# A change to a kernel

A Trainium2 kernel in raw Bass. Each change is traced through the code before it is run; then its result is given, and at the end why.

## The inputs

From the reference program:

~~~python
D_MODEL = 1024
BATCH = 1
SEQ = 256
DEPTH = 2
HEAD_DIM = 64
N_ATTN_HEADS = 8
N_KV_HEADS = 2
GQA_GROUP = N_ATTN_HEADS // N_KV_HEADS
ATTN_WIDTH = N_ATTN_HEADS * HEAD_DIM
KV_WIDTH = N_KV_HEADS * HEAD_DIM
ROPE_DIM = HEAD_DIM // 4
ROPE_THETA = 500000.0
DILATED_PATTERNS = ((128, 1), (512, 4), (2048, 16))
ATTN_BLOCK = 128
SSM_HEAD_DIM = 64
SSM_HEADS = 16
SSM_INNER = SSM_HEADS * SSM_HEAD_DIM
SSM_GROUPS = 2
D_STATE = 128
CONV_WIDTH = 4
CHUNK = 128
CONV_CH = SSM_INNER + 2 * SSM_GROUPS * D_STATE
MIX_WIDTH = ATTN_WIDTH + SSM_INNER
Q_END = ATTN_WIDTH
K_END = Q_END + KV_WIDTH
V_END = K_END + KV_WIDTH
Z_END = V_END + SSM_INNER
XBC_END = Z_END + CONV_CH
IN_PROJ = XBC_END + SSM_HEADS
FFN_HIDDEN = ((8 * D_MODEL + 3 * 256 - 1) // (3 * 256)) * 256
EPS = 1e-5
DEPTH_2 = 4
N_HEADS = D_MODEL // HEAD_DIM
D_FF = 2816
NORM_EPS = 1e-6
N_MIXERS = 3
REL_BUCKETS = 32
REL_MAX_DIST = 1024
QBLK = 128
A_KV_HEADS = 2
A_WINDOW = 128
B_KV_GROUPS = 4
CMP_LEN = 32
def setup_inputs(seed=0):
    out = dict(first_inputs(seed))
    for name, value in second_inputs(seed + 1).items():
        if name != "x":
            out[name + "_2"] = value
    return out
def setup_inputs(seed=0):
    import zlib
    import numpy as np
    out = dict(_drawn_inputs(seed))
    spreads = {}
    factors = {}
    for name, (base, spread) in spreads.items():
        noise = np.random.default_rng([zlib.crc32(name.encode()), seed]).standard_normal(out[name].shape)
        drawn = base * np.exp(spread * noise) if base else spread * noise
        out[name] = __import__('jax').numpy.asarray(drawn.astype(out[name].dtype))
    for name, factor in factors.items():
        out[name] = (out[name] * factor).astype(out[name].dtype)
    return out
~~~

## The kernel

This version passes the check below. Parts that the changes do not touch are left out, as marked.

~~~python
import math
from contextlib import ExitStack
import numpy as np
import concourse.bass as bass
from concourse import mybir
F32 = mybir.dt.float32
F32R = mybir.dt.float32r
I32 = mybir.dt.int32
ALU = mybir.AluOpType
ACT = mybir.ActivationFunctionType
AX_X = mybir.AxisListType.X
P = 128
SEQ = 256
NT = SEQ // P
D = 1024
# ... lines 16 to 32 left out
NH = 16
EPS2 = 1e-6
BG = 4
CMP_LEN, CMP_STRIDE, CMP_HIDDEN = 32, 16, 256
# ... lines 37 to 40 left out
SLOT = 2048
SMALL = 807
SLOT_B = 1024
CC = {}
# ... lines 45 to 95 left out
    def __init__(self, kind, block=0, layer=0, half=0, j=0):
        self.kind, self.block, self.layer, self.half, self.j = kind, block, layer, half, j
def plan_stages():
    st = []
    for l in range(2):
        st.append(Stage("hybrid", layer=l))
# ... lines 102 to 108 left out
KINDS = {
    "hybrid": (14, 20, 4, 4),
    "A": (5, 9, 8, 8),
# ... lines 112 to 123 stand in the diff
    for k, s in enumerate(stages):
        s.k = k
        s.a0, s.b0, s.unit0, s.pair0, s.proj0 = a, b, units, pairs, proj
        s.gain0, s.dup0, s.out0, s.pre, s.post, s.narrow = gains, dups, outs, pre, post, narrow
        s.ffn_no, s.mix_no = b // FT, mixers
        mixers += s.kind in KINDS
        narrow += s.kind in ("hybrid", "B")
        outs += s.kind != "final"
        pre += s.kind != "final"
        post += s.kind in ("A", "B", "C") or (s.kind == "ffn" and s.block == 2)
# ... lines 134 to 138 left out
        else:
            n = KINDS[s.kind]
            proj, a, units, pairs = proj + n[0] - (4 if s.kind == "B" else 0), a + n[1], units + n[2], pairs + n[3]
            gains += s.kind != "hybrid"
            dups += DUPS[s.kind]
    A_TOTAL, B_TOTAL = a, b
    ctx = ExitStack()
    with ctx:
# ... lines 147 to 150 left out
        x = sb("x", [P, NT, D])
# ... lines 152 to 154 left out
        oT_hi, oT_lo = sb("oT_hi", [P, 12, SEQ], F32R), sb("oT_lo", [P, 12, SEQ], F32R)
        raw_a = sb("raw_a", [P, 2, SLOT])
        hi_a, lo_a = sb("hi_a", [P, 2, SLOT], F32R), sb("lo_a", [P, 2, SLOT], F32R)
        raw_b = sb("raw_b", [P, 2, SLOT_B])
        hi_b, lo_b = sb("hi_b", [P, 2, SLOT_B], F32R), sb("lo_b", [P, 2, SLOT_B], F32R)
        b_hi3, b_lo3 = (v[:, 0:4, :].rearrange("p k t -> p (k t)") for v in (oT_hi, oT_lo))
        h_hi3, h_lo3 = oT_hi[:, 4, :], oT_lo[:, 4, :]
# ... lines 162 to 165 left out
        arena = sb("arena", [P, 18432])
        def C(name, rows=P):
            lo, hi = CC[name]
            if lo >= KEPT_COLS:
                return setup_const[0:rows, lo - KEPT_COLS:hi - KEPT_COLS]
            return const[0:rows, lo:hi]
        ident = C("ident")
# ... lines 173 to 177 left out
        def ar(at, width):
            assert at + width <= 18432
            return arena[:, at:at + width]
# ... lines 181 to 184 left out
        kT2 = ar(11264, 2048).rearrange("p (u t) -> p u t", u=8)
        v2 = ar(13312, 2048).rearrange("p (t d) -> p t d", t=NT)
        probs = [ar(at, 768).rearrange("p (h c) -> p h c", h=2) for at in (15360, 16128, 6144)]
# ... lines 188 to 195 left out
        w2dup = ar(14336, 512).rearrange("p (m e d) -> p m e d", m=2, e=2)
        kcd = ar(16384, 128).rearrange("p (g h n) -> p g h n", g=BG, h=2)
        vcb = ar(14336, 512).rearrange("p (g e d) -> p g e d", g=BG, e=2)
# ... lines 199 to 204 stand in the diff
        hidr = ar(7168, 1024)
        cmp_cols = ar(15360, 512).rearrange("p (e t) -> p e t", e=2)
        pc = ar(16896, 1024)
# ... lines 208 to 213 left out
        mTs = [ar(at, 2048).rearrange("p (h l) -> p h l", h=SSM_HEADS) for at in (2048, 11264)]
# ... lines 215 to 246 left out
        dtb, alog, dskip = (sm(32).rearrange("p (l h) -> p l h", l=2) for _ in range(3))
# ... lines 248 to 256 left out
        acc = ctx.enter_context(nc.psum_tensor("acc", [P, 4, 512], F32))
# ... lines 258 to 262 left out
        a_hi, a_lo, a_used = sem("a_hi"), sem("a_lo"), sem("a_used")
# ... lines 264 to 268 left out
        out_done, post_sq, post_part, post_sum = sem("out_done"), sem("post_sq"), sem("post_part"), sem("post_sum")
# ... lines 270 to 275 left out
        k_dup, k_dup2 = sem("k_dup"), sem("k_dup2")
        narrow_out, narrow_turned = sem("narrow_out"), sem("narrow_turned")
        score_ready, soft_ready, exp_ready, rden_ready, prob_ready = sem("score_ready"), sem("soft_ready"), sem("exp_ready"), sem("rden_ready"), sem("prob_ready")
# ... lines 279 to 290 left out
        z_ready, z_hi, z_lo = sem("z_ready"), sem("z_hi"), sem("z_lo")
# ... lines 292 to 299 left out
        scratch = nc.dram_tensor("bias_rows", (NH, 640), F32).ap()
        spread = nc.dram_tensor("bias_spread", (NH, P, 640), F32).ap()
        def slot_sources(s, i):
            w_in = {"hybrid": "w_in", "A": "a_w_in_2", "B": "b_w_in_2", "C": "c_w_in_2"}[s.kind]
            w_out = {"hybrid": "w_out", "A": "a_w_out_2", "B": "b_w_out_2", "C": "c_w_out_2"}[s.kind]
            l = s.layer if s.kind == "hybrid" else s.j if s.kind == "A" else 0
            n_proj = KINDS[s.kind][0]
            n_all = KINDS[s.kind][1]
            n_out = OUT_SLOTS[s.kind]
            if s.kind == "B" and B_SLOTS[min(i, 14)][0] == "w1":
                m, half = B_SLOTS[i][1] // 2, B_SLOTS[i][1] % 2
                src = T["b_cmp_w1_2"][0, m].rearrange("(k p) n -> p k n", p=P)[:, half * 8:half * 8 + 8, :]
                return [(k0, 256, src[:, k0:k0 + 4, :]) for k0 in (0, 4)]
            if i < n_proj:
                c0, width = proj_columns(s, i)
                src = T[w_in][l].rearrange("(k p) n -> p k n", p=P)[:, :, c0:c0 + width]
                return [(k0, width, src[:, k0:k0 + 4, :]) for k0 in (0, 4)]
            r = 2 * (i - (n_all - n_out))
            src = T[w_out][l].rearrange("(k p) n -> p k n", p=P)
            return [(4 * e, 256, src[:, r + e, :].rearrange("p (k n) -> p k n", k=4)) for e in range(2)]
        def proj_columns(s, i):
            if s.kind == "hybrid":
# ... lines 322 to 324 left out
            if s.kind == "B":
                kind, r = B_SLOTS[i]
                first = {"c": 1024, "q": 0, "k": 1536, "v": 1792, "g": 2560, "w1": 0}[kind]
                return first + (512 if kind in "kv" else 256) * r, 48 if kind == "g" else 256
            if s.kind == "A":
                return 256 * (0, 4, 1, 2, 3)[i], 256
            if s.kind == "C":
# ... lines 332 to 338 stand in the diff
            return buf[:, n % 2, :].rearrange("p (k n) -> p k n", k=8)
        def stage_slot(n):
            for s in stages:
                if s.kind != "final" and s.a0 <= n < s.a0 + (FT if s.kind == "ffn" else KINDS[s.kind][1]):
                    return s, n - s.a0
            return None, 0
        def hi_slot_a(act, n, width=256, par=None):
            par = n % 2 if par is None else par
            act.wait_ge(a_full[par], fills(n, par, 32))
            if not isinstance(n, int) or n >= 2:
                act.wait_ge(a_used, n - 1)
            nc.scalar.activation(a_view(hi_a, par)[:, :, 0:width], a_view(raw_a, par)[:, :, 0:width],
# ... lines 351 to 355 left out
        def lo_slot_a(dve, n, width=256, par=None):
            par = n % 2 if par is None else par
            dve.wait_ge(a_hi, n + 1)
            nc.vector.tensor_tensor(a_view(lo_a, par)[:, :, 0:width], a_view(raw_a, par)[:, :, 0:width],
                                    a_view(hi_a, par)[:, :, 0:width].bitcast(F32), ALU.subtract).then_inc(a_lo, 1)
# ... lines 361 to 365 left out
        def lo_slot_b(dve, m, par, tail=False):
            dve.wait_ge(b_hi, m + 1)
            hi, lo = (b_hi3, b_lo3) if tail else (hi_b[:, par, :], lo_b[:, par, :])
            nc.vector.tensor_tensor(lo, raw_b[:, par, :], hi.bitcast(F32), ALU.subtract).then_inc(b_lo, 1)
        def ahead_a(split, eng, n):
            s, i = stage_slot(n)
            if s is not None:
# ... lines 373 to 425 left out
        def pre_pe(pe, s, tiles=range(NT)):
# ... lines 427 to 452 left out
        def square_x(act, s, t):
            wait_x(act, s, t, 1)
            act.drain()
            nc.scalar.activation(junk, x[:, t, :], ACT.Square, scale=D ** -0.5, accum_out=ssx[:, t:t + 1]).then_inc(sq_act, 1)
            if after_final(s):
                act.wait_ge(xg_ready, 2 * t + 2)
                act.drain()
                nc.scalar.activation(junk, xn[:, t, :], ACT.Square, scale=D ** -0.5, accum_out=ssxg[:, t:t + 1]).then_inc(final_sq, 1)
# ... lines 461 to 501 left out
        def wait_out(eng, s, t, c):
            if 2 * t + c < 3:
                eng.wait_ge(out_done, 3 * s.out0 + 2 * t + c + 1)
            elif s.kind == "ffn":
                eng.wait_ge(b_used, s.b0 + FT)
            else:
                eng.wait_ge(a_used, s.a0 + KINDS[s.kind][1])
# ... lines 509 to 546 left out
        def first_products(pe, s, target, w_hi, w_lo):
            for part in range(3):
                if part == 1:
                    pe.wait_ge(a_lo, s.a0 + 1)
# ... lines 551 to 562 left out
        def first_tile_pe(pe, s):
# ... lines 564 to 578 left out
            pe.wait_ge(a_lo, s.a0 + 1)
# ... lines 580 to 585 left out
            low_x(1).then_inc(a_used, 1)
# ... lines 587 to 591 left out
        def ffn_in_pe(pe, s, n, m, pa, pm, second=False):
# ... lines 593 to 597 left out
            for e in range(2):
                for kt in range(KT):
                    nc.tensor.matmul(banks[:, e, :], w_hi[:, kt, e * P:(e + 1) * P], xT[:, :, kt, :], start=(kt == 0), stop=False)
                if e == 0:
                    pe.wait_ge(a_lo, n + 1)
# ... lines 603 to 608 left out
            mm.then_inc(a_used, 1)
        def last_in_pe(pe, s):
# ... lines 611 to 614 left out
            for e in range(2):
# ... lines 616 to 619 left out
                if e == 0:
                    pe.wait_ge(a_lo, n + 1)
                for kt in range(KT):
                    mm = nc.tensor.matmul(o, w_lo[:, kt, half], xT_hi[:, kt, :], start=False, stop=(kt == KT - 1))
                mm.then_inc(a_used if e else gate_done, 1)
        def down_pe(lhs_hi, lhs_lo, w_hi, w_lo, start, stop):
            for t in range(NT):
                for c in range(2):
# ... lines 628 to 630 left out
                    if stop and 2 * t + c < 3:
                        mm.then_inc(out_done, 1)
# ... lines 633 to 649 left out
        def ffn_last_pe(pe, s):
            tiles = ((h_hi[:, 1, :], h_lo[:, 1, :], hi_b[:, 1, :], lo_b[:, 1, :]),
                     (h_hi[:, 0, :], h_lo[:, 0, :], hi_b[:, 0, :], lo_b[:, 0, :]), (h_hi3, h_lo3, b_hi3, b_lo3))
            def bank_pe(j, t, c):
                l_hi, l_lo, r_hi, r_lo = tiles[j]
                w = slice(c * 512, (c + 1) * 512)
                for i, (l, r) in enumerate(((l_hi, r_hi), (l_hi, r_lo), (l_lo, r_hi))):
                    mm = nc.tensor.matmul(acc[:, 2 * t + c, :], l[:, t * P:(t + 1) * P], r[:, w], start=False, stop=(j == 2 and i == 2))
                return mm
# ... lines 659 to 666 left out
            for c in range(2):
                bank_pe(2, 0, c).then_inc(out_done, 1)
            for j in range(3):
                mm = bank_pe(j, 1, 0)
            mm.then_inc(out_done, 1)
            for j in range(3):
                bank_pe(j, 1, 1).then_inc(b_used, 1)
        def ffn_tile_act(act, n, m, pa, pm, tail, ffn_no):
            act.wait_ge(a_used, n + 1)
# ... lines 676 to 689 left out
        def first_tile_act(act, s):
            n, m = s.a0, s.b0
            act.wait_ge(a_used, n + 1)
# ... lines 693 to 704 left out
        def first_tile_dve(dve, s):
# ... lines 706 to 716 left out
            nc.vector.tensor_tensor(h_lo[:, 0, :], gu[:, 1, 0:256], h_hi[:, 0, :].bitcast(F32), ALU.subtract).then_inc(hid_lo, 1)
# ... lines 718 to 748 left out
        def ffn_last_dve(dve, n, m, ffn_no, more_a):
# ... lines 750 to 752 left out
            dve.wait_ge(a_used, n + 1)
# ... lines 754 to 758 left out
            nc.vector.tensor_tensor(h_lo3, hh32[:, 1, :], h_hi3.bitcast(F32), ALU.subtract).then_inc(hid_lo, 1)
# ... lines 760 to 781 left out
        def ffn_sync(sp, s):
# ... lines 783 to 790 left out
            def tile(n, m, j, pa, pm):
                dst = a_view(raw_a, pa)
                if not isinstance(n, int) or n >= 2:
                    sp.wait_ge(a_lo, n - 1)
# ... lines 795 to 819 left out
        def mixer_sync(sp, s):
# ... lines 821 to 825 left out
            for i in range(KINDS[s.kind][1]):
                n = s.a0 + i
                if s.k == 0 and i == 1:
                    for dst, src in late_loads():
                        sp.dma_start(dst, src).then_inc(late_loaded, 16)
                if s.kind == "B":
                    copies_B(sp, s, i)
                if n >= 2:
                    sp.wait_ge(a_lo, n - 1)
                for k0, width, src in slot_sources(s, i):
                    sp.dma_start(a_view(raw_a, n)[:, k0:k0 + 4, 0:width], src).then_inc(a_full[n % 2], 16)
# ... lines 837 to 841 left out
        def proj_pe(pe, s, i):
# ... lines 843 to 854 left out
            if i == 0:
                pe.wait_ge(a_hi, n + 1)
                first_products(pe, s, lambda e, part: (bank[:, e * 256:(e + 1) * 256], e == 0, e == 1), w_hi, w_lo).then_inc(a_used, 1)
# ... lines 858 to 860 left out
            for low in range(2):
                if low:
                    pe.wait_ge(a_lo, n + 1)
                for j, job in enumerate(jobs):
# ... lines 865 to 883 left out
            mm.then_inc(a_used, 1)
        def proj_done(eng, p):
            eng.wait_ge(proj_out[p % 2], p // 2 + 1)
        def evacuate(eng, s, i, copy):
            n, p = s.a0 + i, proj_no(s, i)
            eng.wait_ge(a_used, n + 1)
            copy(gu[:, p % 2, :]).then_inc(proj_out[p % 2], 1)
        def scaled(out, bank, rows=slice(0, P)):
            n = out.shape[1]
            return nc.vector.tensor_tensor(out, bank.rearrange("p (u t) -> p u t", u=n),
                                           rb[rows, :].unsqueeze(1).broadcast_to([out.shape[0], n, SEQ]), ALU.mult)
        def by_token(out, bank, func=ACT.Copy, factor=None):
            for t in range(NT):
                ins = nc.scalar.activation(out[:, t, :], bank[:, t, :], func, scale=(rstdx if factor is None else factor)[:, t:t + 1])
            return ins
        def out_ready(pe, s, k):
            if s.kind == "hybrid" and k >= 4:
# ... lines 901 to 926 stand in the diff
                return w, 0, kT1[:, g, :], (v1, g * HD, g * HD), C("dilated").unsqueeze(1).broadcast_to([P, 2, 384])
            if s.kind == "A":
                g = 2 * w // 8
                return w, 0, kT2[:, g, :], (v2, g * HD, g * HD), bias[:, 2 * w:2 * w + 2, :]
            if s.kind == "B":
                u, br = w // 2, w % 2
                g = 2 * u // 4
                return u, br, kT2[:, 4 * br + g, :], (v2b, 256 * br + g * HD, 256 * br + g * HD), bias[:, 2 * u:2 * u + 2, :]
            return w, 0, kT2[:, w, :], (v2, 2 * w * HD, (2 * w + 1) * HD), bias[:, 2 * w:2 * w + 2, :]
        def n_units(s):
            return KINDS[s.kind][2]
        def soft_max_dve(dve, s, k):
# ... lines 939 to 941 left out
            for t, (c0, c1) in enumerate(((0, 128), (128, 384))):
                ins = nc.vector.tensor_reduce(n4[:, :, t:t + 1], prob[:, :, c0:c1], AX_X, ALU.max, negate=True)
            if s.kind == "A":
# ... lines 945 to 951 left out
        def rden_dve(dve, s, w):
# ... lines 953 to 955 left out
            if s.kind == "A":
# ... lines 957 to 959 left out
            if s.kind == "B":
# ... lines 961 to 982 left out
        def dup_keys(act, kt, tiles):
            for c in tiles:
                src, dst = (slice(0, 64), slice(64, 128)) if c % 2 == 0 else (slice(64, 128), slice(0, 64))
                act.dma_start(kt[dst, c, :], kt[src, c, :]).then_inc(k_dup, 16)
        def half_keys(kt, c, bank):
            low, high = slice(0, 64), slice(64, 128)
            nc.vector.tensor_tensor(kt[low, c, :], bank[low, 0:256], rb[low, :], ALU.mult)
            return nc.vector.tensor_tensor(kt[high, c + 1, :], bank[high, 0:256], rb[high, :], ALU.mult)
# ... lines 991 to 1002 left out
        def evac_C(i):
            r = i // 3
            def qk(bank):
                return scaled((qT2, kT2)[i % 3][:, 2 * r:2 * r + 2, :], bank)
# ... lines 1007 to 1009 left out
        def scored(s, p):
            if s.kind == "hybrid":
                return (p - 8) // 2 if p in (8, 10, 12, 14) else None
            if s.kind == "B":
                return p - 26 if 26 <= p < 42 else None
            w = p - 5 if s.kind == "A" else 2 * (p // 6) + p % 2 if p % 6 > 3 else -1
            return w if 0 <= w < n_units(s) else None
        def unit_slots(s, w):
            r = w // 2
            if s.kind == "hybrid":
                return (), (1,)
            if s.kind == "B":
                return (B_SLOTS.index(("q", w // 4)), B_SLOTS.index(("k", w % 2))), (13, 14)
            if s.kind == "A":
# ... lines 1024 to 1026 left out
        def score_banks(s, w):
            late = w > last_early(s)
            if s.kind == "hybrid":
                return acc[:, 0, :], acc[:, 1, :]
            return (gu[:, 0, :], gu[:, 1, :]) if late else (acc[:, 2 * (w % 2), :], acc[:, 2 * (w % 2) + 1, :])
        def last_early(s):
            return {"A": 4, "B": 5}.get(s.kind, n_units(s) - 1)
        def woven_scores_pe(pe, s, w):
            g = s.unit0 + w
            u, _, kt, _, _ = unit(s, w)
            for i in unit_slots(s, w)[0]:
                proj_done(pe, proj_no(s, i))
            if DUPS[s.kind] and w == 0:
                pe.wait_ge(k_dup, 16 * (s.dup0 + DUPS[s.kind]))
# ... lines 1041 to 1047 stand in the diff
                    pe.wait_ge(soft_ready, g)
            elif w > last_early(s):
                proj_done(pe, proj_no(s, KINDS[s.kind][0] - 2))
                proj_done(pe, proj_no(s, KINDS[s.kind][0] - 1))
# ... lines 1052 to 1054 left out
            q = qT1 if s.kind == "hybrid" else qT2
            for t in (1, 0):
                for hh in range(2):
                    r = slice(64 * hh, 64 * hh + 64)
# ... lines 1059 to 1061 left out
        def woven_turn_pe(pe, s, w):
# ... lines 1063 to 1066 left out
            if s.kind == "B":
# ... lines 1068 to 1079 left out
        def woven_values_pe(pe, s, w):
            g = s.unit0 + w
            pair = (w - 1, w) if s.kind == "B" else (w,)
# ... lines 1083 to 1085 left out
            for j in pair:
                v, probs_t = unit(s, j)[3][0], probT[:, (s.unit0 + j) % 2, :]
                for t in range(NT):
                    for hh in range(2):
                        c, r = unit(s, j)[3][1 + hh], slice(64 * hh, 64 * hh + 64)
# ... lines 1091 to 1114 left out
        def narrow_proj_pe(pe, s, i):
# ... lines 1116 to 1118 left out
            pe.wait_ge(a_lo, n + 1)
            proj_done(pe, p - 2)
            for e in range(2):
# ... lines 1122 to 1128 left out
                if e == 1:
                    mm.then_inc(a_used, 1)
                end_pe(pe, s, 2 * i + e)
        def narrow_copy_act(act, s, i, staged):
            width = slot_words(s, i)
            act.wait_ge(a_used, s.a0 + i + 1)
# ... lines 1135 to 1148 left out
        def woven_proj_pe(pe, s, i):
# ... lines 1150 to 1154 left out
            for e in range(2):
# ... lines 1156 to 1166 left out
                if e == 0:
                    pe.wait_ge(a_lo, n + 1)
# ... lines 1169 to 1173 left out
                if e == 1:
                    mm.then_inc(a_used, 1)
                end_pe(pe, s, 2 * i + e)
        def woven_out_pe(pe, s, r):
# ... lines 1178 to 1183 left out
            pe.wait_ge(a_lo, n + 1)
# ... lines 1185 to 1190 left out
        def out_slice_pe(pe, s, r, e, p):
            n = s.a0 + KINDS[s.kind][0] + r
            k = 2 * r + e
            for t in range(NT):
                if t:
                    middle_pe(pe, s, p)
                for c in range(2):
                    w = slice(e * D + c * 512, e * D + (c + 1) * 512)
                    l_hi, l_lo = oT_hi[:, k, t * P:(t + 1) * P], oT_lo[:, k, t * P:(t + 1) * P]
# ... lines 1200 to 1203 left out
            if e == 1:
                mm.then_inc(a_used, 1)
# ... lines 1206 to 1245 left out
        def values_act(act, s, u):
            act.wait_ge(o_ready, s.pair0 + u + 1)
            nc.scalar.activation(oT_hi[:, u, :], tp[:, 1, 256:512], ACT.Copy).then_inc(o_hi, 1)
        def exp_act(act, s, w):
            g = s.unit0 + w
            b, prob = g % 2, probs[g % 3]
            act.wait_ge(soft_ready, g + 1)
            for hh in range(2):
                nc.scalar.activation(prob[:, hh, 0:128], prob[:, hh, 0:128], ACT.Exp,
                                     bias=nmax[:, b, 2 * hh:2 * hh + 1], accum_out=den[:, b, 2 * hh:2 * hh + 1])
                ins = nc.scalar.activation(prob[:, hh, 128:384], prob[:, hh, 128:384], ACT.Exp,
                                           bias=nmax[:, b, 2 * hh + 1:2 * hh + 2], accum_out=den[:, b, 2 * hh + 1:2 * hh + 2])
            if s.kind == "A":
                ins = nc.scalar.activation(esink[:, b, :], sarg[:, b, :], ACT.Exp)
            ins.then_inc(exp_ready, 1)
        def ac_dve(dve, s):
            evac = evac_A if s.kind == "A" else evac_C
            n_proj, n_all = KINDS[s.kind][0], KINDS[s.kind][1]
            pre_dve(dve, s)
            dve.wait_ge(scratch_in, 48 if s.kind == "A" and s.j == 0 else 64 if s.kind == "C" else 80)
            dve.wait_ge(rb_ready, s.pre + 1)
            for i in range(1, n_all):
                for h in range(2):
# ... lines 1269 to 1271 left out
                    behind = s.kind == "A" and i < n_proj - 1
                    if h == 1 and not behind:
                        ahead_a(lo_slot_a, dve, s.a0 + i + 1)
                    if scored(s, p - 3) is not None:
                        values_dve(dve, s, scored(s, p - 3))
                    if scored(s, p) is not None:
                        woven_soft_dve(dve, s, scored(s, p))
                    if h == 1 and behind:
                        ahead_a(lo_slot_a, dve, s.a0 + i + 1)
                    if scored(s, p - 1) is not None:
                        if scored(s, p - 3) is not None:
# ... lines 1283 to 1285 left out
        def values_dve(dve, s, u):
            dve.wait_ge(o_hi, s.pair0 + u + 1)
            nc.vector.tensor_tensor(oT_lo[:, u, :], tp[:, 1, 256:512], oT_hi[:, u, :].bitcast(F32),
                                    ALU.subtract).then_inc(o_lo, 1)
        def woven_soft_dve(dve, s, w):
# ... lines 1291 to 1293 left out
            at = 0 if s.kind == "hybrid" else 2 * (w % 2)
            scores = gu[:, :, 0:384] if late else acc[:, at:at + 2, 0:384]
# ... lines 1296 to 1299 left out
        def evac_B(i):
            kind, r = B_SLOTS[i]
            def q(bank):
                return scaled(qT2[:, 2 * r:2 * r + 2, :], bank)
# ... lines 1304 to 1311 stand in the diff
        def gate_exp(bank):
            return by_token(gexp.rearrange("p (t c) -> p t c", t=2), bank, ACT.Exp, nrstdx)
        def shift_rows(sp, m):
            for e in range(2):
                src = craw[64 * e:64 * e + 64, m, :, :]
                sp.dma_start(zsh[0:64, e:4:2, 0:256], src).then_inc(zsh_full, 16)
# ... lines 1318 to 1326 stand in the diff
                sp.wait_ge(zsh_clear, 1)
                shift_rows(sp, 0)
            if i == 6:
                proj_done(sp, s.proj0 + 1)
# ... lines 1331 to 1335 left out
            if i == 15:
                proj_done(sp, proj_no(s, 12))
                copy_keys(sp, 1, k_dup2)
        def w1_pe(pe, s, i):
            m, q = B_SLOTS[i][1] // 2, B_SLOTS[i][1] % 2
            n = s.a0 + i
            pe.wait_ge(z_lo, m + 1)
            pe.wait_ge(a_hi, n + 1)
            o = tp[0:64, m, 0:256]
            for low in range(2):
                if low:
                    pe.wait_ge(a_lo, n + 1)
                for kk in range(8):
                    j = 8 * q + kk
                    c = slice(64 * (j % 4), 64 * (j % 4) + 64)
                    xh, xl = oT_hi[:, 4 * m + j // 4, c], oT_lo[:, 4 * m + j // 4, c]
                    wh, wl = a_view(hi_a, n)[:, kk, :], a_view(lo_a, n)[:, kk, :]
                    if low:
                        mm = nc.tensor.matmul(o, xh, wl, start=False, stop=(j == CJ - 1))
                    else:
                        nc.tensor.matmul(o, xh, wh, start=(j == 0), stop=False)
# ... lines 1357 to 1365 stand in the diff
            if p == 22:
                narrow_turn_pe(pe, s, 10, g_cols)
            if p == 22:
# ... lines 1369 to 1391 left out
        def cmp_scores_pe(pe, s):
            for kind, r in B_SLOTS:
                if kind == "q":
                    proj_done(pe, proj_no(s, B_SLOTS.index((kind, r))))
            pe.wait_ge(ckv_out, 2)
            for half in range(2):
                for q in range(4):
                    u, r = 4 * half + q, slice(32 * q, 32 * q + 32)
# ... lines 1400 to 1417 left out
        def b_pe(pe, s):
            pre_pe(pe, s)
            for i in range(KINDS["B"][0]):
# ... lines 1421 to 1425 left out
                    narrow_proj_pe(pe, s, i)
                else:
                    woven_proj_pe(pe, s, i)
# ... lines 1429 to 1434 stand in the diff
                pe.wait_ge(o_lo, s.pair0 + k + 1)
                if k % 2 == 0:
                    pe.wait_ge(a_lo, s.a0 + KINDS["B"][0] + k // 2 + 1)
# ... lines 1438 to 1448 stand in the diff
                ahead_a(split, eng, s.a0 + (hi[p] if p in hi else p // 2 + 1))
        def b_act(act, s):
            pre_act(act, s)
            rows_act(act, s)
# ... lines 1453 to 1458 stand in the diff
                if p % 2 == 0 and i <= 15 and tokens_first(s, i - 1):
                    evacuate(act, s, i - 1, evac_B(i - 1))
                if p == 22:
# ... lines 1462 to 1480 stand in the diff
                        ins = nc.scalar.activation(kcd[r, :, h, :], acc[r, 2, 0:64].rearrange("p (g n) -> p g n", g=BG), ACT.Copy)
                    ins.then_inc(ckv_out, 1)
                    act.wait_ge(cmp_kv, 2)
                    act.wait_ge(vcb_clear, 1)
                    for q in range(4):
                        r = slice(32 * q, 32 * q + 32)
# ... lines 1487 to 1495 left out
                    nc.scalar.activation(pv, pv, ACT.Exp).then_inc(cmp_exp, 1)
                if p == 27:
                    for q in range(2):
# ... lines 1499 to 1505 stand in the diff
                        act.wait_ge(o_lo, s.pair0 + (p - 31) // 2 + 1)
                    turned_act(act, s, scored(s, p - 3))
                ahead_b(hi_slot_a, act, s, p)
            post_act(act, s)
        def b_dve(dve, s):
# ... lines 1511 to 1513 left out
            dve.wait_ge(rb_ready, s.pre + 1)
            nc.vector.memset(zsh, 0.0).then_inc(zsh_clear, 1)
            for p in range(2, 48):
# ... lines 1517 to 1529 stand in the diff
                    front_rden_dve(dve, s, p)
                if p % 2 and p >= 27:
                    ahead_b(lo_slot_a, dve, s, p)
            post_dve(dve, s)
        def front_rden_dve(dve, s, p):
            if scored(s, p - 3) is not None:
# ... lines 1536 to 1554 stand in the diff
                    for g in range(BG):
# ... lines 1556 to 1562 stand in the diff
                cmp_soft_dve(dve)
            if p == 24:
                proj_done(dve, proj_no(s, 10))
                nc.vector.tensor_scalar(gexp, gexp, 1.0, None, ALU.add)
                dve.drain()
                nc.vector.reciprocal(gates, gexp.rearrange("p (t c) -> p t c", t=2))
# ... lines 1569 to 1574 stand in the diff
            for g in range(BG):
                src = zsh[:, g, :].rearrange("p (n c) -> p c n", c=CMP_STRIDE)
                for half in range(2):
                    pos = cols[:, 1, 48 + 16 * m + 8 * half:48 + 16 * m + 8 * half + 8].unsqueeze(2).broadcast_to([P, 8, 16])
                    ins = nc.vector.tensor_tensor(z4[:, 8 * half:8 * half + 8, g, :], src[:, 0:16:2, half:half + 16],
                                                  pos, ALU.add)
            ins.then_inc(z_ready, 1)
        def cmp_soft_dve(dve):
# ... lines 1583 to 1585 left out
            for t in range(NT):
                nc.vector.scalar_tensor_tensor(p4[:, t, :, 0:16], acc[:, 1, 256 * t:256 * t + 256].rearrange("p (h c) -> p h c", h=NH),
                                               HD ** -0.5, C("cmpbias")[:, 16 * t:16 * t + 16].unsqueeze(1).broadcast_to([P, NH, 16]),
# ... lines 1589 to 1593 left out
            for t in range(NT):
                ins = nc.vector.tensor_tensor(p4[:, t, :, 0:16], p4[:, t, :, 0:16],
                                              mx[:, t, :].unsqueeze(2).broadcast_to([P, NH, 16]), ALU.subtract)
            ins.then_inc(cmp_sub, 1)
        def cmp_probs_dve(dve):
# ... lines 1599 to 1601 left out
            for t in range(NT):
                nc.vector.tensor_tensor(p4[:, t, :, 0:16], p4[:, t, :, 0:16],
                                        C("cmpok")[:, 16 * t:16 * t + 16].unsqueeze(1).broadcast_to([P, NH, 16]), ALU.mult)
# ... lines 1605 to 1630 left out
        def rot_pe(pe, s, r):
# ... lines 1632 to 1634 left out
            at, src = ((3, qT1[:, 0:2, :]), (2, kraw1), (2, qT1[:, 2:4, :]))[r]
            nc.tensor.matmul(acc[:, at, 0:(256 if r == 1 else 512)], C("rot"), src, start=True, stop=True).then_inc(rope_pe, 1)
# ... lines 1637 to 1811 left out
        def hybrid_dve(dve, s):
# ... lines 1813 to 1816 left out
            for i in range(1, KINDS[s.kind][1]):
                for h in range(2):
# ... lines 1819 to 1834 left out
                    if p == 12:
# ... lines 1836 to 1838 left out
                        nc.vector.tensor_tensor(csd, ncs[:, 0:16], ncs[:, 32:48], ALU.subtract).then_inc(cs_out, 1)
# ... lines 1840 to 1886 left out
        def rope_dve_(dve, s, r):
# ... lines 1888 to 1890 left out
            at = (2, 3, 2)[r]
# ... lines 1892 to 2022 left out
        def bias_sync(sp, s, k, windowed=False):
# ... lines 2024 to 2026 left out
            src = bass.AP(spread.tensor, 511 if windowed else (255, 127, 255)[k], [[639, P], [P * 640, NH], [1, P]])
            sp.dma_start(bias[:, :, k * P:(k + 1) * P], src).then_inc(scratch_in, 16)
# ... lines 2029 to 2069 left out
        def bias_row_pe(pe):
            pe.wait_ge(late_loaded, 16 * LATE_LOADS)
            nc.tensor.matmul(tp[0:NH, 1, 0:384], rtab[0:NBUCKET, :], C("bucket", NBUCKET), start=True, stop=True).then_inc(rows_ps, 1)
# ... lines 2073 to 2118 left out
        def _(sp):
            for dst, src in setup_loads():
                sp.dma_start(dst, src).then_inc(loaded, 16)
# ... lines 2122 to 2130 left out
        def _(pool):
            for s in stages:
# ... lines 2133 to 2139 left out
                if s.k == 1:
                    for h in range(NH):
                        pool.wait_ge(a_lo, s.a0 + 3 + h)
                        src = bass.AP(scratch.tensor, h * 640, [[640, 1], [0, P], [1, 640]])
                        pool.dma_start(spread[h:h + 1], src).then_inc(spread_out, 16)
# ... lines 2145 to 2157 left out
        def _(act):
# ... lines 2159 to 2163 left out
        def _(dve):
# ... lines 2165 to 2168 left out
        def _(pe):
# ... lines 2170 to 2179 left out
def kernel(**inputs):
# ... lines 2181 to 2185 left out
    T = {n[3:]: nc.dram_tensor(n, a.shape, mybir.dt.from_np(a.dtype), kind="ExternalInput").ap() for n, a in arrays.items()}
# ... lines 2187 to 2189 left out
~~~

## The check

Each version is built for the chip and then run in the instruction-level simulator with its race detector on. The run must end, and the outputs must be finite and agree with the reference within bounds. A version can fail by a data race, a semaphore race, a deadlock, NaN or inf, wrong values, a read of memory that it has not written, or a refusal by the build. The simulator fills memory that was never written with NaN and refuses most reads of bytes that still belong to an earlier tile.

## Change 1, to the kernel above

~~~diff
--- before.py
+++ after.py
@@ -112,12 +112,12 @@
     "B": (15, 19, 16, 8),
     "C": (12, 16, 8, 8),
 }
-DUPS = {"hybrid": 2, "A": 2, "B": 2, "C": 0}
+DUPS = {"hybrid": 2, "A": 2, "B": 4, "C": 0}
 HY_SLOTS = (("q", 0), ("kv", 0), ("q", 1), ("dt", 0), ("xbc", 4), ("xbc", 5), ("xbc", 0), ("xbc", 1), ("xbc", 2), ("xbc", 3),
             ("z", 0), ("z", 1), ("z", 2), ("z", 3))
-B_SLOTS = (("c", 0), ("c", 1), ("q", 0), ("q", 1), ("w1", 0), ("w1", 1), ("w1", 2), ("w1", 3), ("q", 2), ("q", 3),
+B_SLOTS = (("c", 0), ("c", 1), ("q", 0), ("q", 1), ("w1", 0), ("w1", 1), ("q", 2), ("w1", 2), ("w1", 3), ("q", 3),
            ("g", 0), ("k", 0), ("k", 1), ("v", 0), ("v", 1))
-B_OUT = {33: 0, 35: 1, 37: 2, 39: 3, 41: 4, 44: 5}
+B_OUT = {33: 0, 35: 1, 37: 2, 39: 3, 41: 4, 43: 5}
 OUT_SLOTS = {"hybrid": 6, "A": 4, "B": 4, "C": 4}
 def build_block(nc, T, out, stages):
     a = b = mixers = units = pairs = proj = gains = dups = outs = pre = post = narrow = 0
@@ -199,6 +199,7 @@
         g_cols = ar(14848, 256)
         gates = ar(15168, 96).rearrange("p (t c) -> p t c", t=NT)
         craw = ar(15360, 1024).rearrange("p (m u t) -> p m u t", m=2, u=2)
+        kraw2 = [ar(at, 512).rearrange("p (u t) -> p u t", u=2) for at in (15872, 15360)]
         zsh = ar(16896, 4 * 272).rearrange("p (g t) -> p g t", g=BG)
         zpos = [ar(6144, 1024), ar(7168, 1024)]
         hidt = ar(15360, 512).rearrange("p (m c) -> p m c", m=2)
@@ -332,7 +333,7 @@
                 return 256 * (4 * (i % 3) + i // 3), 256
             return 256 * i, 256
         def proj_no(s, i):
-            return s.proj0 + i - (4 if s.kind == "B" and i > 7 else 0)
+            return s.proj0 + i - (sum(kind == "w1" for kind, _ in B_SLOTS[:i]) if s.kind == "B" else 0)
         def slot_words(s, i):
             return proj_columns(s, i)[1] if i < KINDS[s.kind][0] else 256
         def a_view(buf, n):
@@ -901,26 +902,30 @@
                 pe.wait_ge(yturn_lo, 4 * s.layer + (k - 4) // 2 + 1)
             else:
                 pe.wait_ge(o_lo, s.pair0 + k + 1)
-        def last_out_pe(pe, s):
+        def last_bank_pe(s, t, c, e):
             r = OUT_SLOTS[s.kind] - 1
-            n = s.a0 + KINDS[s.kind][0] + r
-            def bank_pe(t, c, e):
-                k = 2 * r + e
-                l_hi, l_lo = oT_hi[:, k, t * P:(t + 1) * P], oT_lo[:, k, t * P:(t + 1) * P]
-                w = slice(e * D + c * 512, e * D + (c + 1) * 512)
-                for i, (l, w) in enumerate(((l_hi, hi_a[:, n % 2, w]), (l_hi, lo_a[:, n % 2, w]), (l_lo, hi_a[:, n % 2, w]))):
-                    mm = nc.tensor.matmul(acc[:, 2 * t + c, :], l, w, start=False, stop=(e == 1 and i == 2))
-                return mm
-            pe.wait_ge(a_lo, n + 1)
+            n, k = s.a0 + KINDS[s.kind][0] + r, 2 * r + e
+            l_hi, l_lo = oT_hi[:, k, t * P:(t + 1) * P], oT_lo[:, k, t * P:(t + 1) * P]
+            w = slice(e * D + c * 512, e * D + (c + 1) * 512)
+            for i, (l, w) in enumerate(((l_hi, hi_a[:, n % 2, w]), (l_hi, lo_a[:, n % 2, w]), (l_lo, hi_a[:, n % 2, w]))):
+                mm = nc.tensor.matmul(acc[:, 2 * t + c, :], l, w, start=False, stop=(e == 1 and i == 2))
+            return mm
+        def last_open_pe(pe, s):
+            r = OUT_SLOTS[s.kind] - 1
+            pe.wait_ge(a_lo, s.a0 + KINDS[s.kind][0] + r + 1)
             out_ready(pe, s, 2 * r)
             for t, c in ((0, 0), (0, 1), (1, 0)):
-                bank_pe(t, c, 0)
-            out_ready(pe, s, 2 * r + 1)
+                last_bank_pe(s, t, c, 0)
+        def last_close_pe(pe, s):
+            out_ready(pe, s, 2 * OUT_SLOTS[s.kind] - 1)
             for c in range(2):
-                bank_pe(0, c, 1).then_inc(out_done, 1)
-            bank_pe(1, 1, 0)
-            bank_pe(1, 0, 1).then_inc(out_done, 1)
-            bank_pe(1, 1, 1).then_inc(a_used, 1)
+                last_bank_pe(s, 0, c, 1).then_inc(out_done, 1)
+            last_bank_pe(s, 1, 1, 0)
+            last_bank_pe(s, 1, 0, 1).then_inc(out_done, 1)
+            last_bank_pe(s, 1, 1, 1).then_inc(a_used, 1)
+        def last_out_pe(pe, s):
+            last_open_pe(pe, s)
+            last_close_pe(pe, s)
         def unit(s, w):
             if s.kind == "hybrid":
                 g = 2 * w // (H1 // KV1)
@@ -1041,7 +1046,7 @@
             if s.kind == "B" and w == 0:
                 pe.wait_ge(cmp_sub, 1)
             if s.kind == "B" and w == 1:
-                pe.wait_ge(k_dup2, 32)
+                pe.wait_ge(k_dup2, 64)
             if s.kind == "hybrid":
                 pe.wait_ge(rope_dve, 3 * s.layer + 2 + w // 2)
                 if w >= 1:
@@ -1304,8 +1309,7 @@
             def c(bank):
                 return scaled(craw[:, r, :, :], bank)
             def k(bank):
-                half_keys(kT2, 4 * r, bank[:, 0:256])
-                return half_keys(kT2, 4 * r + 2, bank[:, 256:512])
+                return scaled(kraw2[r], bank)
             def v(bank):
                 return by_token(v2b[:, :, 256 * r:256 * r + 256], bank.rearrange("p (t d) -> p t d", t=2))
             return {"q": q, "c": c, "k": k, "v": v}[kind]
@@ -1318,9 +1322,9 @@
                 sp.dma_start(zsh[64:128, e:4:2, 0:255], src[:, :, 1:256]).then_inc(zsh_full, 16)
         def copy_keys(sp, r, done):
             for e in range(2):
-                a, b = (slice(0, 64), slice(64, 128)) if e == 0 else (slice(64, 128), slice(0, 64))
-                tiles = slice(4 * r + e, 4 * r + 4, 2)
-                sp.dma_start(kT2[b, tiles, :], kT2[a, tiles, :]).then_inc(done, 16)
+                src = kraw2[r][64 * e:64 * e + 64, :, :]
+                for rows_ in (slice(0, 64), slice(64, 128)):
+                    sp.dma_start(kT2[rows_, 4 * r + e:4 * r + 4:2, :], src).then_inc(done, 16)
         def copies_B(sp, s, i):
             if i == 4:
                 proj_done(sp, s.proj0)
@@ -1357,9 +1361,9 @@
                         nc.tensor.matmul(o, xl, wh, start=False, stop=False)
             mm.then_inc(a_used, 1)
         def compress_pe(pe, s, p):
-            if p == 17:
+            if p == 18:
                 hid_turn_pe(pe)
-            if p == 18:
+            if p == 19:
                 cmp_keys_pe(pe)
             if p == 21:
                 cmp_scores_pe(pe, s)
@@ -1429,6 +1433,8 @@
             for p in range(30, 45):
                 if p not in B_OUT:
                     middle_pe(pe, s, p)
+                    if p == 44:
+                        last_open_pe(pe, s)
                     end_pe(pe, s, p)
                     continue
                 k = B_OUT[p]
@@ -1438,11 +1444,11 @@
                 if k == 0:
                     pe.wait_ge(soft_ready, s.unit0 + last_early(s) + 1)
                 out_slice_pe(pe, s, k // 2, k % 2, p)
-            last_out_pe(pe, s)
+            last_close_pe(pe, s)
         def b_steps():
             return range(2, 47)
         def ahead_b(split, eng, s, p):
-            hi = {31: 16, 36: 17, 40: 18, 46: 19}
+            hi = {34: 16, 36: 17, 40: 18, 44: 19}
             if split is lo_slot_a:
                 p -= 1
             if p in hi or (p % 2 == 0 and p < 30):
@@ -1453,6 +1459,8 @@
             for p in b_steps():
                 i = p // 2
                 if scored(s, p - 4) is not None and scored(s, p - 4) % 2:
+                    if scored(s, p - 1) is not None:
+                        exp_act(act, s, scored(s, p - 1))
                     values_act(act, s, scored(s, p - 4) // 2)
                 if scored(s, p - 3) is not None and p % 2 == 0:
                     turned_act(act, s, scored(s, p - 3))
@@ -1462,19 +1470,19 @@
                     narrow_copy_act(act, s, 10, g_cols)
                 if p == 23:
                     narrow_evac_act(act, s, 10, gate_exp)
-                if p in (6, 9):
-                    m = (p - 6) // 3
+                if p in (6, 13):
+                    m = (p - 6) // 7
                     act.wait_ge(z_ready, m + 1)
                     nc.scalar.activation(oT_hi[:, 4 * m:4 * m + 4, :], zpos[m].rearrange("p (k t) -> p k t", k=4), ACT.Copy)\
                         .then_inc(z_hi, 1)
-                if p in (12, 16):
-                    m = (p - 12) // 4
+                if p in (12, 18):
+                    m = (p - 12) // 6
                     act.wait_ge(a_used, s.a0 + p // 2)
                     nc.scalar.activation(hidt[0:64, m, :], tp[0:64, m, 0:256], ACT.Gelu_apprx_tanh).then_inc(cmp_hid, 1)
-                if p == 18:
+                if p == 19:
                     act.wait_ge(hid_turned, 1)
                     nc.scalar.activation(hid2, acc[:, 0, 0:P], ACT.Copy).then_inc(hid_out, 1)
-                if p == 19:
+                if p == 20:
                     act.wait_ge(cmp_kv, 1)
                     for h in range(2):
                         r = slice(64 * h, 64 * h + 64)
@@ -1499,7 +1507,7 @@
                         act.wait_ge(cmp_pt, q + 1)
                         nc.scalar.activation(pcT[:, 2 * q:2 * q + 2, :], tp[:, q, :].rearrange("p (g t) -> p g t", g=2),
                                              ACT.Copy).then_inc(cmp_pt_out, 1)
-                if scored(s, p - 1) is not None:
+                if scored(s, p - 1) is not None and not (p > 29 and p % 2):
                     exp_act(act, s, scored(s, p - 1))
                 if scored(s, p - 3) is not None and p % 2:
                     if p > 29:
@@ -1517,13 +1525,15 @@
                 i = p // 2
                 if p % 2 == 0 and i <= 15 and proj_modes(s)[i - 1] == "f":
                     evacuate(dve, s, i - 1, evac_B(i - 1))
-                if scored(s, p - 4) is not None and scored(s, p - 4) % 2:
-                    values_dve(dve, s, scored(s, p - 4) // 2)
+                if p in (7, 13):
+                    z_low_dve(dve, (p - 7) // 6)
                 if p % 2 == 0 or p < 27:
                     ahead_b(lo_slot_a, dve, s, p)
                 compress_dve(dve, s, p)
                 if p % 2 and scored(s, p - 1) is not None:
                     front_rden_dve(dve, s, p)
+                if scored(s, p - 4) is not None and scored(s, p - 4) % 2:
+                    values_dve(dve, s, scored(s, p - 4) // 2)
                 if scored(s, p) is not None:
                     woven_soft_dve(dve, s, scored(s, p))
                 if p % 2 == 0 and scored(s, p - 1) is not None:
@@ -1536,19 +1546,14 @@
                 dve.wait_ge(prob_ready, s.unit0 + scored(s, p - 3) + 1)
             rden_dve(dve, s, scored(s, p - 1))
         def compress_dve(dve, s, p):
-            if p in (5, 8):
-                positions_dve(dve, (p - 5) // 3)
-            if p in (7, 10):
-                m = (p - 7) // 3
-                dve.wait_ge(z_hi, m + 1)
-                nc.vector.tensor_tensor(oT_lo[:, 4 * m:4 * m + 4, :], zpos[m].rearrange("p (k t) -> p k t", k=4),
-                                        oT_hi[:, 4 * m:4 * m + 4, :].bitcast(F32), ALU.subtract).then_inc(z_lo, 1)
-            if p == 12:
+            if p in (5, 11):
+                positions_dve(dve, (p - 5) // 6)
+            if p == 14:
                 dve.drain()
                 nc.vector.memset(hidr, 0.0)
             if p == 13:
                 nc.vector.memset(pc, 0.0)
-            if p == 18:
+            if p == 19:
                 dve.wait_ge(hid_turned, 2)
                 hr = hidr.rearrange("p (e g h n) -> p e g h n", e=2, g=BG, h=4)
                 for e in range(2):
@@ -1556,7 +1561,7 @@
                         c = 64 * e + 16 * g
                         ins = nc.vector.tensor_copy(hr[:, e, g, :, 0:16], acc[:, 1, c:c + 16].unsqueeze(1).broadcast_to([P, 4, 16]))
                 ins.then_inc(hid_rep, 1)
-            if p == 19:
+            if p == 20:
                 dve.wait_ge(cmp_kv, 2)
                 nc.vector.memset(vcb, 0.0).then_inc(vcb_clear, 1)
             if p == 23:
@@ -1569,6 +1574,10 @@
                 dve.drain()
             if p == 25:
                 cmp_probs_dve(dve)
+        def z_low_dve(dve, m):
+            dve.wait_ge(z_hi, m + 1)
+            nc.vector.tensor_tensor(oT_lo[:, 4 * m:4 * m + 4, :], zpos[m].rearrange("p (k t) -> p k t", k=4),
+                                    oT_hi[:, 4 * m:4 * m + 4, :].bitcast(F32), ALU.subtract).then_inc(z_lo, 1)
         def positions_dve(dve, m):
             dve.wait_ge(zsh_full, 16 * (4 + 4 * m))
             z4 = zpos[m].rearrange("p (j g n) -> p j g n", j=CJ, g=BG)
~~~

### Trace

1. Hunks in order.
- `DUPS["B"]` goes 2 to 4. In `B_SLOTS`, q2 moves to slot 6 and w1 parts 2 and 3 to slots 7 and 8. `B_OUT` key 44 becomes 43.
- `kraw2` is new, at words 15872 and 15360.
- `proj_no` counts the w1 slots before `i`.
- `last_out_pe` splits into `last_bank_pe`, `last_open_pe` and `last_close_pe`.
- The `k_dup2` wait goes 32 to 64. `k(bank)` writes `kraw2`, and `copy_keys` fills both halves of `kT2` with four DMAs.
- `compress_pe` steps move to 18 and 19. `b_pe` opens the last slice at p=44. The `ahead_b` table changes.
- In `b_act`, odd-step `exp_act` goes before `values_act`, and the z, gelu, hid2 and kcd steps move.
- In `b_dve`, `z_low_dve` becomes its own function at p=7 and 13, and `values_dve` goes after `front_rden_dve`. Positions, the `hidr` memset, hid_rep and the `vcb` memset move.

2. Key counts. Each `copy_keys` call issues 2 × 2 DMAs at 16, so 64. The first call raises `k_dup` by 64. The wait is `16 * (s.dup0 + DUPS[s.kind])`, 64 above the stage's base, and later stages take `dups += 4`. The second call gives `k_dup2` 64, matching the wait at w=1. Both are full totals, so no partial DMA completion can meet them.

3. Key layout. The old code put the low half of bank columns 0:256 in tile 4r, the high half in 4r+1, and the next columns in 4r+2 and 4r+3. The new source `kraw2[r][64e:64e+64, u, :]` goes to `4*r+e:4*r+4:2`, tile 4r+e+2u, for both row halves. That is the same mapping plus the duplicate, and both sides are [64,2,256]. Partitions are named in dim 0 only, as the Trainium skill's DMA page requires.

4. Does `kraw2` overlay live bytes? `kraw2[0]` is words 15872..16383 and is written at DVE p=24 (slot 11). `craw` m=1 lies there; its shift DMAs were waited by `positions_dve(1)` through `zsh_full` 128. `kraw2[1]` is 15360..15871, written at p=26. `hidt` there was read by `hid_turn_pe` at p=18, whose `hid_turned` DVE waits for at p=19. The hidden uses of `cmp_cols` at 15360 are not printed, so nothing is concluded about them.

5. Do probabilities overwrite `kraw2` before its DMAs finish? `probs[0]` is 15360..16127 and `probs[1]` is 16128..16895. w=0 softmax needs its scores, and PE took them after `k_dup`, so `kraw2[0]` has been read. `kraw2[1]` meets only `probs[0]`. If `unit0` is 16 (two hybrids and one A before B), w=0 uses `probs[1]`, w=1 uses 6144 and w=2 uses `probs[0]`, after PE waited `k_dup2` 64. The stage list is partly left out. The ordering closes on that reading.

6. Projection numbers. Slots 0..3 give 0..3, slot 6 gives 6-2=4, slot 9 gives 9-4=5, slot 10 gives 6, slots 11 to 14 give 7 to 10. Bank parity alternates with no repeats. Slots 11 and 12 keep their numbers, so the sync waits still name the same evacuations. `slot_sources` reads `B_SLOTS`. The table behind `proj_modes` is left out.

7. Compression, m=0. DVE p=5 writes `zpos[0]`; ACT p=6 gives `z_hi` 1; DVE p=7 gives `z_lo` 1. PE slots 4 and 5 follow. ACT p=12 waits `a_used` a0+6, exactly slots 0..5. Is slot 4's low part behind a circular wait? It is split at DVE p=7 after `z_low_dve`, which needs only ACT p=6. No cycle.

8. Compression, m=1. Positions run at p=11, ACT p=13 copies high, and DVE p=13 subtracts before slot 7's low split. ACT split slot 7 high at p=12. PE slots 7 and 8 use `z_lo` 2. ACT p=18 waits a0+9, slots 0..8. The `hidr` memset overlays `zpos[1]` (7168) but runs at p=14, after DVE's wait on `z_hi` 2 and a drain. The `pc` memset at p=13 overlays `zsh`; its readers fed `z_ready` 2, and `z_hi` 2 proves them complete, since `z_low_dve` now precedes `compress_dve`.

9. Turning the hidden rows. PE p=18 needs the second gelu (ACT 18). ACT 19 copies `acc` bank 0, DVE 19 copies bank 1. PE 19 makes keys and values; ACT 20 and DVE 20 take `cmp_kv`. DVE's `vcb` memset overlays `w2dup` after `cmp_kv` 2. PE 21 needs q3, evacuated at DVE 20 from slot 9, and `ckv_out` 2 from ACT 20. No wait points forward.

10. Exp coverage. At odd p 31..41, `scored(p-4)` is 1..11, all odd, so the new early call runs exp for w=4..14 even. The later call is excluded only for odd p above 29. p=29 and the even steps keep it. Every unit gets exactly one exp.

11. Could moving `values_dve` deadlock? At p=31 DVE front_rden waits exp of w=4, and ACT issues that before `values_act(0)`. ACT then posts `o_hi`, DVE posts `o_lo`, and only afterwards does ACT's `o_lo` wait before `turned_act` need it: `(31-31)//2+1` = 1. At p=43 it is 7, matching pair 6 at DVE 43. The exp needs soft of the previous DVE step. Both engines take the same order, so the loop is broken.

12. Output slots. High splits are 34:16, 36:17, 40:18, 44:19. Slot 17 waits for slot 15, finished at p=35. Slot 18 waits for slot 16, finished at 39. Slot 19 waits for slot 17, finished at 43. Low splits come one step later: 35, 37, 41, 45. PE needs them at 37, 41 and 44, with slot 19 in the next stage. Slice k=5 at 43 needs pair 5, produced at DVE 41.

13. Opening at 44. `last_open_pe` needs slot 18's low part (DVE 41) and pair 6 (w=13), taken at ACT and DVE 43. Its exact PE values step is left out, but ACT's step at w+4 suggests it is issued by PE p=43. The remaining `end_pe(44)` does not feed pair 6 on this pattern. Late scores use `gu`, so `acc` stays with the output. `last_close_pe` adds e=1 with `stop` and posts the same three `out_done` and one `a_used`. The tuple in `last_bank_pe` is built before `w` is rebound. The other mixers, through `last_out_pe`, keep their old order.

14. Weighing. The riskiest access is `kraw2[1]` and its DMA reads under `probs[0]`; the `k_dup2` wait of 64 closes it. A hidden alias at 15360 or a hidden mode table leaves some risk, but no printed line leads to a failure. The forecast is a pass.

Verdict before the run: it passes the check (chance of passing: 77 in 100).

### Result

The version passed the check. It also gave the right result on a Trainium2 chip.

## Why change 1 passed

A near version failed with a data race:

~~~text
RaceCondition: Single-core race (core 0)
WRITE(arena) without proper synchronization with prior op WRITE(arena) which is DVE instruction #1388, but this WRITE is only synchronized with DVE instructions through #1385.
Prior Instruction I-6398 : DVE TensorTensor wait:S[a_used]>=172 out=[dt.float32@arena_set+16384:[[18432, 128], [1, 512]]] in=[dt.float32@gu_set+512:[[1024, 128], [1, 512]], dt.float32@rb_set:[[256, 128], [0, 2], [1, 256]]] op=AluOpType.mult  update:S[proj_out1]++1
[cut]
~~~

From that version to this one:

~~~diff
--- before.py
+++ after.py
@@ -200,5 +200,5 @@
         gates = ar(15168, 96).rearrange("p (t c) -> p t c", t=NT)
         craw = ar(15360, 1024).rearrange("p (m u t) -> p m u t", m=2, u=2)
-        kraw2 = [ar(at, 512).rearrange("p (u t) -> p u t", u=2) for at in (15872, 16384)]
+        kraw2 = [ar(at, 512).rearrange("p (u t) -> p u t", u=2) for at in (15872, 15360)]
         zsh = ar(16896, 4 * 272).rearrange("p (g t) -> p g t", g=BG)
         zpos = [ar(6144, 1024), ar(7168, 1024)]
~~~

The riskiest spot is the new staging buffer `kraw2[1]`, because it shares the arena with the probability tiles. Here it starts at 15360 and spans 15360..15871, inside `probs[0]` (15360..16127). By the printed unit counts, if two hybrids of 4 and one A of 8 come before it (the stage list is partly left out), B starts at unit 16. Unit 0 then uses `probs[1]`, unit 1 the tile at 6144, and unit 2 `probs[0]`. Before unit 1's scores PE executes `pe.wait_ge(k_dup2, 64)`, the full count of four DMAs. So the staging write and its DMA reads are over before unit 2 touches `probs[0]`.

The near version put `kraw2[1]` at 16384, so 16384..16895, inside `probs[1]` (16128..16895). Its message names a DVE multiply writing 512 words at `arena_set+16384`, which matches `scaled(kraw2[r], bank)` with r=1. The later write is cut. It is likely unit 0's softmax write into `probs[1]`, which follows that evacuation at p=26. Unit 0 never waits on `k_dup2`, so the DMA reads would be exposed as well; no run shows that.

The deciding rule comes from the message: a write needs synchronization with an earlier DVE write of the same bytes, and here it reached only through #1385, not #1388. The buffer placement in the code decides which unit meets it.

The trace in hindsight. The forecast was right. Step 5 decided it: it mapped units to probability tiles and tied `kraw2[1]` to `probs[0]` and the `k_dup2` wait of 64. Step 5 rests on the partly hidden stage list, and step 4 leaves the readers of `cmp_cols` open. Step 6 leaves the mode table open, and step 13 infers the place of unit 13's values step from ACT's order. The pass settles those doubts for the simulator, and the chip gave the right result too.

To carry over. When a change stages data in arena words that rotating tiles also use, compute which unit first takes the overlapping tile and check that this unit, not a later one, comes after the wait that covers the staging buffer's write and its DMA reads.
